# A change to a kernel

A Trainium2 kernel in Tile for eight cores. Each change is traced through the code before it is run; then its result is given, and at the end why.

## The inputs

From the reference program:

~~~python
D_MODEL = 1024
BATCH = 1
SEQ = 512
DEPTH = 2
CHUNK = 64
N_A_LAYERS = DEPTH // 2
N_B_LAYERS = DEPTH - N_A_LAYERS
EPS = 1e-6
RET_HEADS = 4
RET_DK = D_MODEL // RET_HEADS
RET_DV = 2 * RET_DK
RET_QK = RET_HEADS * RET_DK
RET_V = RET_HEADS * RET_DV
RET_IN = 2 * RET_QK + 2 * RET_V
ROPE_BASE = 10000.0
DIFF_HEAD_DIM = 64
DIFF_HEADS = D_MODEL // (2 * DIFF_HEAD_DIM)
DIFF_QK = DIFF_HEADS * 2 * DIFF_HEAD_DIM
DIFF_V = DIFF_HEADS * 2 * DIFF_HEAD_DIM
Q_BLOCK = 128
N_GROUPS = 4
EXPERTS_PER_GROUP = 4
N_EXPERTS = N_GROUPS * EXPERTS_PER_GROUP
TOP_K_IN_GROUP = 2
EXPERT_HIDDEN = D_MODEL
ROUTE_BLOCK = 128
kernel_name = 'yoco_retention_diffattn_hmoe_adaln'
_drawn_inputs = setup_float32
def setup_float32(seed: int = 0) -> dict:
    key = jax.random.key(0)
    ks = jax.random.split(key, 32)
    f32 = jnp.float32
    D = D_MODEL
    def nrm(k, shape, fan_in):
        return jax.random.normal(k, shape, f32) * (fan_in ** -0.5)
    def gain(k, shape):
        return 1.0 + 0.02 * jax.random.normal(k, shape, f32)
    def small(k, shape):
        return 0.01 * jax.random.normal(k, shape, f32)
    return {
        'x': jax.random.normal(ks[0], (BATCH, SEQ, D), f32),
        'c': jax.random.normal(ks[1], (BATCH, D), f32),
        'ada_w': nrm(ks[2], (DEPTH, D, 6 * D), D),
        'ada_b': small(ks[3], (DEPTH, 6 * D)),
        'norm_mix': gain(ks[4], (DEPTH, D)),
        'norm_ffn': gain(ks[5], (DEPTH, D)),
        'ret_w_in': nrm(ks[6], (N_A_LAYERS, D, RET_IN), D),
        'ret_gn': gain(ks[7], (N_A_LAYERS, RET_V)),
        'ret_w_out': nrm(ks[8], (N_A_LAYERS, RET_V, D), RET_V),
        'kv_ada_w': nrm(ks[9], (D, 2 * D), D),
        'kv_ada_b': small(ks[10], (2 * D,)),
        'kv_norm': gain(ks[11], (D,)),
        'kv_w': nrm(ks[12], (D, DIFF_QK + DIFF_V), D),
        'k_norm': gain(ks[13], (DIFF_HEAD_DIM,)),
        'diff_w_q': nrm(ks[14], (N_B_LAYERS, D, DIFF_QK), D),
        'q_norm': gain(ks[15], (N_B_LAYERS, DIFF_HEAD_DIM)),
        'diff_lam': 0.1 * jax.random.normal(ks[16], (N_B_LAYERS, 4, DIFF_HEAD_DIM), f32),
        'diff_subln': gain(ks[17], (N_B_LAYERS, 2 * DIFF_HEAD_DIM)),
        'diff_w_out': nrm(ks[18], (N_B_LAYERS, DIFF_V, D), DIFF_V),
        'moe_w_group': nrm(ks[19], (DEPTH, D, N_GROUPS), D),
        'moe_b_group': small(ks[20], (DEPTH, N_GROUPS)),
        'moe_w_expert': nrm(ks[21], (DEPTH, D, N_EXPERTS), D),
        'moe_b_expert': small(ks[22], (DEPTH, N_EXPERTS)),
        'moe_w1': nrm(ks[23], (DEPTH, N_EXPERTS, D, EXPERT_HIDDEN), D),
        'moe_w3': nrm(ks[24], (DEPTH, N_EXPERTS, D, EXPERT_HIDDEN), D),
        'moe_w2': nrm(ks[25], (DEPTH, N_EXPERTS, EXPERT_HIDDEN, D), EXPERT_HIDDEN),
    }
def setup_float32(seed=0):
    import zlib
    import numpy as np
    out = dict(_drawn_inputs(seed))
    spreads = {}
    factors = {'kv_ada_b': 3.821,
     'kv_norm': 6.432,
     'k_norm': 6.265,
     'q_norm': 8.0,
     'diff_lam': 2.876,
     'diff_subln': 4.726,
     'moe_b_group': 3.62,
     'moe_b_expert': 3.964}
    for name, (base, spread) in spreads.items():
        noise = np.random.default_rng([zlib.crc32(name.encode()), seed]).standard_normal(out[name].shape)
        drawn = base * np.exp(spread * noise) if base else spread * noise
        out[name] = jnp.asarray(drawn.astype(out[name].dtype))
    for name, factor in factors.items():
        out[name] = (out[name] * factor).astype(out[name].dtype)
    return out
def setup_inputs():
    return {k: jnp.asarray(v).astype(jnp.bfloat16) for k, v in setup_float32(0).items()}
~~~

## The kernel

This version passes the check below. Parts that the changes do not touch are left out, as marked.

~~~python
import math
import numpy as np
from concourse import mybir
import concourse.bass as bass
from concourse.kernels.custom_comms import mesh
G = [list(range(8))]
F32 = mybir.dt.float32
F16 = mybir.dt.float16
BF = mybir.dt.bfloat16
ALU = mybir.AluOpType
ACT = mybir.ActivationFunctionType
AX = mybir.AxisListType
EPS = 1e-6
D = 1024
T = 512
LI = 0.8 - 0.6 * math.exp(-0.3)
# ... lines 17 to 31 left out
def kernel(tc, ins, outs):
# ... lines 33 to 38 left out
    blk = np.zeros((128, 128), np.float32)
# ... lines 40 to 51 left out
    pid = nc.sync.partition_id()
    head = (pid >> 1) & 3
    V, S, PE, GP, SY = nc.vector, nc.scalar, nc.tensor, nc.gpsimd, nc.sync
    from contextlib import ExitStack
    es = ExitStack()
    K = es.enter_context(tc.sbuf_pool(name="K", bufs=1))
# ... lines 58 to 62 left out
    SY.dma_start(out=crow[:], in_=ins["c"][0].rearrange("(k p) -> k p", p=128))
    id32 = K.tile([128, 128], F32, name="id32")
    S.dma_start(out=id32[:], in_=id_d[:, :])
    W = {}
    WN = ["w1a", "w3a", "w1b", "w3b", "w2a", "w2b"]
    def wtile(nm, l):
        W[nm] = K.tile([128, 8, D], BF, name=nm + l, tag=nm)
        return W[nm]
    vh = pid & 1
    def wload(nm, l):
        src = ins["moe_" + nm[:2]]
        t = W[nm][:].rearrange("p k f -> p (k f)").rearrange("p (g f) -> p g f", g=2)
        for gg in range(2):
            e = head + 4 * (gg + (2 if nm[2] == "b" else 0))
            for q in range(2):
                if nm[1] == "2":
                    SY.dma_start(out=t[:, gg, 2048 * q:2048 * q + 2048].rearrange("p (k f) -> p k f", k=2),
                                 in_=src[l, bass.ds(e, 1), bass.ds(vh * 512 + 256 * q, 256), :].rearrange("a (k p) f -> p (a k) f", p=128))
                else:
                    SY.dma_start(out=t[:, gg, 2048 * q:2048 * q + 2048].rearrange("p (k f) -> p k f", k=4),
                                 in_=src[l, bass.ds(e, 1), 512 * q:512 * q + 512, bass.ds(vh * 512, 512)].rearrange("a (k p) f -> p (a k) f", p=128))
# ... lines 84 to 89 left out
    E1f = E1[:].rearrange("p k f -> p (k f)")
    wq, wk, wv, wg = (E1f[:, i * 2048:(i + 1) * 2048].rearrange("p (k f) -> p k f", k=8) for i in range(4))
    wB1 = wtile("w3b", "e")
    ada_w, ada_b = ins["ada_w"], ins["ada_b"]
    awv = [ada_w[l].rearrange("(k p) f -> p k f", p=128) for l in range(2)]
    kvav = ins["kv_ada_w"].rearrange("(k p) f -> p k f", p=128)
    SY.dma_start(out=wA, in_=awv[0][:, :, bass.ds(pid * 256, 256)])
    bA = K.tile([2, 128], BF, name="bA")
    SY.dma_start(out=bA[:], in_=ada_b[0:1, bass.ds(pid * 256, 256)].rearrange("a (j p) -> (a j) p", p=128))
    xs = K.tile([128, 4, D], BF, name="xs", tag="hk")
    for c in range(4):
        SY.dma_start(out=xs[:, c, :], in_=ins["x"][0, c * 128:(c + 1) * 128, :])
# ... lines 102 to 107 stand in the diff
    cos, sin, dec = E3[:, 4, :], E3[:, 5, :], E3[:, 6, :]
    id16 = K.tile([128, 128], F16, name="id16")
    V.tensor_copy(id16[:], id32[:])
    one1 = K.tile([1, 128], F32, name="one1")
    V.memset(one1[:], 1.0)
    mh = K.tile([128, 1], F32, name="mh")
    V.memset(mh[:], -0.5)
    epsc = K.tile([128, 1], F32, name="epsc")
    V.memset(epsc[:], EPS)
# ... lines 117 to 120 left out
    SAB = K.tile([128, 240], F16, name="SAB")
    V.memset(SAB[:], 0.0)
    def warm(n, out, rhs):
        for _ in range(n):
            PE.matmul(out, wz[:], rhs, start=True, stop=True)
    onesb = K.tile([128, 128], BF, name="onesb")
    V.memset(onesb[:], 1.0)
    def rsq(t, n):
        V.tensor_scalar(t, t, 1.0 / n, EPS, ALU.mult, ALU.add)
        GP.tensor_tensor(t, t, mh[0:t.shape[0], :].to_broadcast(list(t.shape)), ALU.pow)
    xcur = K.tile([128, T], F32, name="xcur")
    I16 = mybir.dt.int16
    pouti = K.tile([128, 4, 1026], I16, name="pout")
    pout = pouti[:].bitcast(F16)
    def a2a(dst, src):
        mesh.tile_mesh_alltoall_device(tc, dst, src, "R (S p) c f -> S (R p) c f", sizes=dict(c=4, p=16), replica_groups=G)
    def a2a_y(dst, src):
        mesh.tile_mesh_alltoall_device(tc, dst, src, "R (S p) c f -> S (c p) R f", sizes=dict(c=4, p=16), replica_groups=G)
    def ag(dst, src):
        mesh.tile_mesh_allgather_device(tc, dst, src, "R (h p) f -> S (R p) h f", sizes=dict(h=8, p=16), replica_groups=G)
    def ag_w(dst, src):
        mesh.tile_mesh_allgather_device(tc, dst, src, "R (c p) f -> S (R p) c f", sizes=dict(c=4, p=16), replica_groups=G)
    def own_rstd(nm, x, junk, pf):
        ss = K.tile([128, 1], F32, name=nm)
        S.activation(junk, x, ACT.Square, accum_out=ss[:])
        PE.matmul(pf, fold32, ss[:], start=True, stop=True)
        V.tensor_scalar(ss[:], pf, EPS, None, ALU.add)
# ... lines 148 to 176 stand in the diff
        S.copy(hT32[:].rearrange("p k t -> p (k t)"), pt)
        V.scalar_tensor_tensor(hw, xa, ss[:], rows[("sh2", l)][:], ALU.mult, ALU.add)
        hall = K.tile([128, 8, T], F16, name="hall%d" % l, tag="x16")
        ag(hall[:], hw)
        wr32, br32 = RC[l]
        pl = pw_[0:64, 0:20]
        for k in range(8):
            PE.matmul(pl, hT32[:, k % 4, 64 * (k // 4):64 * (k // 4) + 64], wr32[:, k, :], start=(k == 0), stop=(k == 7))
        lg = K.tile([64, 20], F32, name="lg%d" % l)
# ... lines 186 to 191 stand in the diff
    hT = K.tile([128, 8, T], F16, name="hT", tag="hT")
    colA = K.tile([128, 16], F32, name="colA")
    nmT = K.tile([128, 8], F32, name="nmT")
    a1 = K.tile([128, 8], F32, name="a1")
    ada0 = DR.tile([8, 4, 128], F32, name="ada0")
    ada1 = DR.tile([8, 8, 128], F32, name="ada1")
    def ada(AP, wt, bt, nb, tg):
# ... lines 199 to 203 left out
        V.tensor_reduce(ac[:], pa[:], AX.X, ALU.add)
        pr = AP.tile([nb, 128], F32, name="pr", tag=tg)
        PE.transpose(pr[:], ac[:], id32[:])
        rw = (K if nb == 8 else R).tile([nb, 128], F32, name="rw%d" % nb)
        V.tensor_tensor(rw[:], pr[:], bt[:], ALU.add)
        return rw
    with tc.psum_pool(name="AP", bufs=1) as AP:
        ca = R.tile([8, 128], F32, name="ca")
# ... lines 212 to 217 left out
        gA = R.tile([16, 128], F32, name="gA")
        mesh.tile_mesh_allgather_device(tc, gA[:], rA[:], "R j f -> S (R j) f", replica_groups=G)
        nm32 = R.tile([8, 128], F32, name="nm32")
        V.tensor_copy(nm32[:], nmr[:])
        pn = AP.tile([128, 8], F32, name="pn", tag="pc")
        PE.transpose(pn[:], nm32[:], id32[0:8, 0:8])
        V.tensor_copy(nmT[:], pn[:])
        ss = K.tile([128, 4], F32, name="ss")
        for c in range(4):
            jk = R.tile([128, D], F32, name="jk", tag=("sT", "o2")[c % 2])
            if c % 2:
# ... lines 229 to 240 stand in the diff
        pts = []
        for k in range(8):
            if k % 2 == 0:
                pt2 = AP.tile([128, 2, T], F16, name="pt%d" % k)
            for c in range(4):
                PE.transpose(pt2[:, k % 2, c * 128:(c + 1) * 128], x16[:, c, k * 128:(k + 1) * 128], id16[:])
            pts.append(pt2[:, k % 2, :])
        pg = AP.tile([128, 16], F32, name="pg", tag="pc")
        PE.transpose(pg[:], gA[:], id32[0:16, 0:16])
        V.tensor_copy(colA[:], pg[:])
# ... lines 251 to 257 stand in the diff
        pwm = AP.tile([128, T], F32, name="pwm", tag="pa")
        warm(5, pwm[:], hT[:, 0, :])
    rows = {}
    def load_row(l, n, dep=None):
        i = ["g1", "sh2", "sc2", "g2"].index(n)
        if (n, l) in (("g1", 0), ("g2", 0), ("g2", 1)):
            t = K.tile([128, D], F32, name="%s_%d" % (n, l), tag="g")
# ... lines 265 to 288 left out
                                 in_=ada1[r, j:j + n_, :].rearrange("j f -> (j f)").partition_broadcast(64))
                    b += n_
        rows[(n, l)] = t
        if n == "sc2":
            nf = K.tile([128, T], BF, name="nf%d" % l, tag="nf")
            for h in range(2):
# ... lines 295 to 303 stand in the diff
    GP.tensor_copy(wv[0:16, 0, 0:4], gA[:, 0:4])
    GP.tensor_copy(wg[0:16, 0, 0:4], gA[:, 0:4])
    SY.dma_start(out=cos, in_=cos_d[:, :])
    SY.dma_start(out=sin, in_=sin_d[:, :])
    SY.dma_start(out=wv, in_=win[:, :, bass.ds(pid * 256 + 2048, 256)])
    SY.dma_start(out=wB0, in_=awv[0][:, :, bass.ds(pid * 512 + 2048, 512)])
    bB0 = K.tile([4, 128], BF, name="bB0")
    SY.dma_start(out=bB0[:], in_=ada_b[0:1, bass.ds(pid * 512 + 2048, 512)].rearrange("a (j p) -> (a j) p", p=128))
    SY.dma_start(out=wg, in_=win[:, :, bass.ds(pid * 256 + 4096, 256)])
    gnr = K.tile([2, 128], BF, name="gnr")
    SY.dma_start(out=gnr[:], in_=ins["ret_gn"][0:1, bass.ds(pid * 256, 256)].rearrange("a (j p) -> (a j) p", p=128))
    SY.dma_start(out=dec, in_=dec_d[bass.ds(head, 1), :, :].rearrange("a p f -> (a p) f"))
    SY.dma_start(out=wo, in_=ins["ret_w_out"][0, bass.ds(pid * 256, 256), :].rearrange("(j p) f -> p j f", p=128))
    bB1 = K.tile([8, 128], BF, name="bB1")
# ... lines 318 to 328 stand in the diff
            SY.dma_start(out=xo16[64 * h + 16 * c:64 * h + 16 * c + 16, :],
                         in_=ins["x"][0, bass.ds(pid * 16 + c * 128, 16), 512 * h:512 * h + 512])
# ... lines 331 to 336 stand in the diff
            SY.dma_start(out=wr[:, l, :, 4:20], in_=ins["moe_w_expert"][l].rearrange("(k p) f -> p k f", p=128))
# ... lines 338 to 350 stand in the diff
    router_consts()
# ... lines 352 to 362 stand in the diff
        pgn = RP.tile([128, 2], F32, name="pgn", tag="ss")
        PE.transpose(pgn[:], gn32[:], id32[0:2, 0:2])
        gnT = K.tile([128, 2], F32, name="gnT")
        V.tensor_copy(gnT[:], pgn[:])
        qk = {}
        for nm, w in (("q", wq), ("k", wk)):
            ps = []
            for j in range(2):
                p = RP.tile([128, T], F32, name="p%d" % j, tag="p%d" % j)
                for k in range(8):
                    PE.matmul(p[:], w[:, k, j * 128:(j + 1) * 128], hT[:, k, :], start=(k == 0), stop=(k == 7))
                ps.append(p)
            r = R.tile([128, 2, T], F16, name=nm + "r")
            t1, t2, t3, t4 = (E3[:, i, :] for i in range(4))
            V.tensor_tensor(t1, ps[0][:], cos, ALU.mult)
            V.tensor_tensor(t2, ps[1][:], sin, ALU.mult)
            GP.tensor_tensor(r[:, 0, :], t1, t2, ALU.subtract)
            V.tensor_tensor(t3, ps[1][:], cos, ALU.mult)
            V.tensor_tensor(t4, ps[0][:], sin, ALU.mult)
            GP.tensor_tensor(r[:, 1, :], t3, t4, ALU.add)
            qk[nm] = r
        rB0 = ada(RP, wB0, bB0, 4, "ss")
        mesh.tile_mesh_allgather_device(tc, ada0[:], rB0[:], "R j f -> S R j f", replica_groups=G)
        late_early_loads()
        v16 = R.tile([128, 4, 256], F16, name="v16")
        for c in range(4):
            p = RP.tile([128, 256], F32, name="pv", tag="p%d" % (c % 2))
            for k in range(8):
                PE.matmul(p[:], hT[:, k, c * 128:(c + 1) * 128], wv[:, k, :], start=(k == 0), stop=(k == 7))
# ... lines 392 to 402 left out
        sT = R.tile([128, 4, T], F16, name="sT")
        for m in range(4):
            n = T - 128 * m
            p = RP.tile([128, T], F32, name="psc", tag="p2")
            for j in range(2):
                PE.matmul(p[:, 0:n], qk["k"][:, j, m * 128:(m + 1) * 128], qk["q"][:, j, m * 128:T], start=(j == 0), stop=(j == 1))
            V.tensor_tensor(sT[:, m, 0:n], p[:, 0:n], dec[:, 0:n], ALU.mult)
        yT = R.tile([128, 2, T], F16, name="yT", tag="kr")
        o2 = R.tile([128, 2, T], BF, name="o2")
        for j in range(2):
            p = RP.tile([128, T], F32, name="po", tag="p%d" % j)
            for m in range(4):
                PE.matmul(p[:, m * 128:T], v16[:, m, j * 128:(j + 1) * 128], sT[:, m, 0:T - 128 * m], start=(m == 0), stop=(m == 3))
            S.activation(o2[:, j, :], p[:], ACT.Square)
            V.scalar_tensor_tensor(yT[:, j, :], p[:], gnT[:, j:j + 1], gs[:, j, :], ALU.mult, ALU.mult)
        pss = RP.tile([128, 4], F32, name="pss", tag="ss")
# ... lines 419 to 421 left out
        V.tensor_copy(pouti[:, :, 1024:1026].bitcast(F32), pss[:].rearrange("p (c o) -> p c o", o=1))
        for c in range(4):
            for hf in range(2):
                p = RP.tile([128, T], F32, name="pw", tag="p%d" % hf)
                for j in range(2):
                    PE.matmul(p[:], yT[:, j, c * 128:(c + 1) * 128], wog[:, j, hf * 512:(hf + 1) * 512], start=(j == 0), stop=(j == 1))
                if hf == 0:
# ... lines 429 to 455 stand in the diff
        dg = K.tile([128, 4, 240], F16, name="dg")
        GP.memset(dg[:], 0.0)
        for h in range(4):
            V.tensor_scalar(dg[:, h, 112:128], SAB[:, 112:128], s4[:, h:h + 1], None, ALU.mult)
        for hf in range(2):
            for h in range(4):
                PE.matmul(pz[:], dg[:, h, 112 - 64 * hf - 16 * h:240 - 64 * hf - 16 * h], rb[:, h, hf * 512:(hf + 1) * 512], start=False, stop=(hf == 1 and h == 3))
        pf = RP.tile([128, 1], F32, name="pfm", tag="ss")
        pt_ = RP.tile([128, T], F32, name="ptm", tag="p1")
        pl_ = RP.tile([128, 20], F32, name="plm", tag="ss")
        hall0, lg0 = ffn_in(0, pz[:], pf[:], pt_[:], pl_, None, True)
# ... lines 467 to 469 left out
    def after_w0(dep):
        for nm in ("w1b", "w3b", "w2a", "w2b"):
            gate(wtile(nm, "0"), dep)
            wload(nm, 0)
    def mid0(dep):
# ... lines 475 to 477 left out
        mesh.tile_mesh_allgather_device(tc, ada1[:], rc[:], "R j f -> S R j f", replica_groups=G)
        env["L1"] = l1_prep(nc, ins, K, SY, V, S, PE, GP, ada1, id32, pid, blk, dep)
# ... lines 480 to 483 left out
    def after_w1(dep):
        for nm in ("w2a", "w2b"):
            gate(wtile(nm, "1"), dep)
            wload(nm, 1)
    env = dict(locals())
    moe(env, 0)
    wq, wk, wv, mc, qn32, _, mk, on, sub, nlam, l1_post = env["L1"]
    with tc.sbuf_pool(name="T1", bufs=1) as R, tc.psum_pool(name="QP", bufs=2) as RP:
# ... lines 492 to 498 stand in the diff
            if nm == "w2b":
                wo = wtile(nm, "o")
                gate(wo, x16[:, 0, 0:4])
                for q in range(4):
                    SY.dma_start(out=wo[:, 2 * q:2 * q + 2, :], in_=ins["diff_w_out"][0, 256 * q:256 * q + 256, :].rearrange("(k p) f -> p k f", p=128))
                continue
            t = wtile(nm, "1")
            gate(t, x16[:, 0, 0:4])
            wload(nm, 1)
        hT = K.tile([128, 8, T], F16, name="hT1", tag="hT")
        hk = K.tile([128, 8, T], F16, name="hk", tag="hk")
        for k in range(8):
            pt = RP.tile([128, T], F16, name="pt1", tag="p%d" % (k % 2))
            for c in range(4):
                PE.transpose(pt[:, c * 128:(c + 1) * 128], x16[:, (k // 4) * 4 + c, (k % 4) * 128:(k % 4 + 1) * 128], id16[:])
            if k in (1, 5):
                V.tensor_scalar(hk[:, k, :], pt[:], mc[:, 2, k:k + 1], mc[:, 3, k:k + 1], ALU.mult, ALU.add)
# ... lines 516 to 541 stand in the diff
            for k in range(8):
# ... lines 543 to 568 stand in the diff
            aT = R.tile([128, T], F16, name="aT", tag="aT", bufs=2)
            S.copy(aT[:, 0:n], pt[:, 0:n])
            po = RP.tile([128, 128], F32, name="po1", tag="p1")
            for j in range(i + 1):
# ... lines 573 to 594 stand in the diff
        for r in range(8):
            PE.transpose(pt[:, r, :], yb[:, r, :], id16[0:64, 0:64])
        V.tensor_copy(yT[:, :, 64:128], pt[:])
        p = RP.tile([128, T], F32, name="pz1", tag="p1")
# ... lines 599 to 605 stand in the diff
        pt_ = RP.tile([128, T], F32, name="ptm1", tag="p0")
        pl_ = RP.tile([128, 20], F32, name="plm1", tag="p2")
        env["hall1"], env["lg1"] = ffn_in(1, xcur[:], pf[:], pt_[:], pl_, None, False)
        load_row(1, "g2")
    moe(env, 1)
    ob = env["ob"]
    og = K.tile([128, 8, T], BF, name="og", tag="x16")
    ag(og[:], ob[:])
    for h in range(2):
        (SY, S)[h].dma_start(out=outs[0][0, :, h * T:(h + 1) * T].rearrange("(c q) d -> q c d", q=128), in_=og[:, 4 * h:4 * h + 4, :])
    es.close()
def l1_prep(nc, ins, K, SY, V, S, PE, GP, ada1, id32, pid, blk, dep):
    wq = K.tile([128, 8, 128], BF, name="wq1")
    wk = K.tile([128, 8, 128], BF, name="wk1")
    wv = K.tile([128, 8, 128], BF, name="wv1")
    adT = K.tile([32, 128], F32, name="adT")
    nr = K.tile([16, 128], BF, name="nr")
    GP.tensor_copy(nr[:, 0:4], dep[0:16, :])
    SY.dma_start(out=nr[0:8, :], in_=ins["norm_mix"][1].rearrange("(k p) -> k p", p=128))
    SY.dma_start(out=nr[8:16, :], in_=ins["kv_norm"].rearrange("(k p) -> k p", p=128))
    qn = K.tile([128, 2], BF, name="qn")
    GP.tensor_copy(qn[:], dep[:, 0:2])
    for hf in range(2):
        SY.dma_start(out=qn[hf * 64:(hf + 1) * 64, 0:1], in_=ins["q_norm"][0].rearrange("(p o) -> p o", o=1))
        SY.dma_start(out=qn[hf * 64:(hf + 1) * 64, 1:2], in_=ins["k_norm"].rearrange("(p o) -> p o", o=1))
    lamt = K.tile([128, 4, 64], BF, name="lamt")
    GP.tensor_copy(lamt[:, 0, 0:4], dep)
    SY.dma_start(out=lamt[:], in_=ins["diff_lam"][0].partition_broadcast(128))
    sub = K.tile([128, 128], BF, name="sub")
    SY.dma_start(out=sub[:], in_=ins["diff_subln"][0].partition_broadcast(128))
    kvw = ins["kv_w"].rearrange("(k p) f -> p k f", p=128)
    mk = K.tile([1, 128], BF, name="mk")
    GP.memset(mk[:], 0.0)
    GP.memset(mk[:, 0:64], -1e30)
    on = K.tile([1, T], BF, name="on")
    GP.memset(on[:], 0.0)
    GP.memset(on[:, T - 64:T], 1.0)
    if True:
        SY.dma_start(out=adT[0:4, :], in_=ada1[1, 2:6, :])
        SY.dma_start(out=adT[4:8, :], in_=ada1[2, 0:4, :])
        SY.dma_start(out=adT[8:14, :], in_=ada1[0, 0:6, :])
        SY.dma_start(out=adT[14:16, :], in_=ada1[1, 0:2, :])
# ... lines 648 to 650 left out
        SY.dma_start(out=wq[:], in_=ins["diff_w_q"][0].rearrange("(k p) f -> p k f", p=128)[:, :, bass.ds(pid * 128, 128)])
        SY.dma_start(out=wk[:], in_=kvw[:, :, bass.ds(pid * 128, 128)])
        SY.dma_start(out=wv[:], in_=kvw[:, :, bass.ds(pid * 128 + 1024, 128)])
    def post(RP, dep):
        pad = RP.tile([128, 32], F32, name="pad", tag="p0")
# ... lines 656 to 659 left out
        GP.tensor_copy(qn32[:], dep[:, 0:2])
        GP.tensor_copy(lp[:, 0, 0:4], dep)
        V.tensor_copy(nr32[:], nr[:])
        p = RP.tile([128, 16], F32, name="pnr", tag="p1")
# ... lines 664 to 666 left out
        for i in range(2):
            V.scalar_tensor_tensor(mc[:, 2 * i, :], pad[:, 16 * i:16 * i + 8], 1.0, nrc[:, 8 * i:8 * i + 8], ALU.add, ALU.mult)
            V.tensor_copy(mc[:, 2 * i + 1, :], pad[:, 16 * i + 8:16 * i + 16])
        V.tensor_scalar(qn32[:, 0:1], qn[:, 0:1], 0.125, None, ALU.mult)
        V.tensor_copy(qn32[:, 1:2], qn[:, 1:2])
        V.tensor_tensor(lp[:], lamt[:, 0:4:2, :], lamt[:, 1:4:2, :], ALU.mult)
        ls = K.tile([128, 2], F32, name="ls")
        V.tensor_reduce(ls[:], lp[:], AX.X, ALU.add)
# ... lines 675 to 684 stand in the diff
    trib, iot, iop, sel = RC["c"]
    I32 = mybir.dt.int32
    ET = mybir.EngineType
    with tc.sbuf_pool(name="M%d" % l, bufs=1) as M, tc.psum_pool(name="MP%d" % l, bufs=1) as MP:
# ... lines 689 to 694 stand in the diff
        gs = M.tile([64, 1], F32, name="gs")
        S.activation(ge[:], lg[:, 0:4], ACT.Exp, bias=gm[:], accum_out=gs[:])
        mk = M.tile([64, 4], F32, name="mk")
        V.tensor_scalar(mk[:], lg[:, 0:4], gm[:], 0.0, ALU.add, ALU.is_ge)
        V.tensor_scalar(mk[:], mk[:], -1.0, 1e30, ALU.add, ALU.mult)
        em = M.tile([64, 16], F32, name="em")
        V.tensor_tensor(em[:].rearrange("p (g e) -> p g e", e=4), lg[:, 4:20].rearrange("p (g e) -> p g e", e=4),
                        mk[:].unsqueeze(2).to_broadcast([64, 4, 4]), ALU.add)
# ... lines 703 to 706 left out
        S.activation(w12[:, 1:2], w12[:, 1:2], ACT.Exp)
        dn = M.tile([64, 1], F32, name="dn")
        V.tensor_scalar(dn[:], w12[:, 1:2], 1.0, gs[:], ALU.add, ALU.mult)
        V.reciprocal(w12[:, 0:1], dn[:])
        V.tensor_tensor(w12[:, 1:2], w12[:, 1:2], w12[:, 0:1], ALU.mult)
        W1 = M.tile([64, 16], F32, name="W1")
        V.tensor_scalar(W1[:], em[:], m8[:, 1:2], w12[:, 1:2], ALU.is_equal, ALU.mult)
        W0 = M.tile([64, 16], F32, name="W0")
        V.tensor_scalar(W0[:], em[:], m8[:, 0:1], w12[:, 0:1], ALU.is_equal, ALU.mult)
        wt = M.tile([64, 16], F16, name="wt")
        V.tensor_tensor(wt[:], W0[:], W1[:], ALU.add)
# ... lines 718 to 728 stand in the diff
        V.tensor_reduce(w4[:], ws[:], AX.X, ALU.add)
        mb = M.tile([128, 4, 4], BF, name="mb")
        V.tensor_scalar(mb[:], w4[:], 0.0, None, ALU.is_gt)
        pos = pm[0][:, 0:16].rearrange("p (c e) -> p c e", e=4)
        cnt = pm[1][:, 0:4]
# ... lines 734 to 737 left out
        PE.matmul(pos, trib[:], mb[:], start=True, stop=False)
        for c in range(3):
            PE.matmul(pos[:, c + 1:4, :], onesb[:], mb[:, c:c + 1, :].to_broadcast([128, 3 - c, 4]), start=False, stop=(c == 2))
        s1 = M.tile([128, 4, 2], F32, name="s1")
        s1b = M.tile([128, 4, 2], F32, name="s1b")
        V.scalar_tensor_tensor(s1[:], pos[:, :, 1:4:2], 1.0, mb[:, :, 1:4:2], ALU.add, ALU.mult)
        V.scalar_tensor_tensor(s1b[:], pos[:, :, 0:4:2], -512.0, mb[:, :, 0:4:2], ALU.add, ALU.mult)
        V.tensor_tensor(s1[:], s1[:], s1b[:], ALU.subtract)
# ... lines 746 to 752 stand in the diff
        Bb = M.tile([128, 4], F32, name="Bb")
        GP.tensor_tensor(nA[:], c4[:, 0:1], c4[:, 1:2], ALU.add)
        GP.tensor_copy(Bb[:, 0:1], c4[:, 0:1])
        GP.tensor_tensor(Bb[:, 2:3], nA[:], c4[:, 2:3], ALU.add)
        GP.tensor_scalar(Bb[:, 1:4:2], Bb[:, 0:4:2], 1.0, None, ALU.add)
        GP.tensor_scalar(ci[:, 4:6], c4[0:1, 0:4:2], -1.0, 512.0, ALU.mult, ALU.add)
        GP.tensor_copy(ci[:, 6:7], nA[0:1, :])
        cs = M.tile([128, 4, 4], F32, name="cs")
        bcB = Bb[:].unsqueeze(1).to_broadcast([128, 4, 4])
        V.tensor_tensor(cs[:, :, 0:4:2], bcB[:, :, 0:4:2], pos[:, :, 0:4:2], ALU.subtract)
        V.tensor_tensor(cs[:, :, 1:4:2], bcB[:, :, 1:4:2], pos[:, :, 1:4:2], ALU.add)
        V.tensor_tensor(cs[:], cs[:], mb[:], ALU.mult)
        s16 = M.tile([128, 2, 4], F16, name="s16")
        with nc.allow_low_precision(reason="one nonzero term; exact in fp16"):
            V.tensor_reduce(s16[:, 0, :], cs[:], AX.X, ALU.add)
            V.tensor_reduce(s16[:, 1, :], w4[:], AX.X, ALU.add)
# ... lines 769 to 773 left out
        def widths(i):
            rgs = vload(ET.PE, i, i + 2, 1)
            for j in (i, i + 1):
                sr = PE.shape_register(j)
                PE.move_shape([sr], [[(1 if j % 2 else -1, rgs[j - i])]])
                srs.append(sr)
        def wv(nm, g):
            t = W[nm + "ab"[g // 2]][:].rearrange("p k f -> p (k f)").rearrange("p (g f) -> p g f", g=2)[:, g % 2, :]
            return t.rearrange("p (k f) -> p k f", f=D if nm == "w2" else 512)
        for i in (0, 2):
            (full,) = vload(ET.Pool, i, i + 1, 1)
            with tc.If(full > 511):
                for n in ("w1", "w3", "w2"):
                    GP.tensor_copy(wv(n, i + 1), wv(n, i))
        def side(ap, g):
            return (ap[..., 0:512] if g % 2 else ap[..., 511::-1]).shape_from_register(srs[g])
        yE = K.tile([128, 2, 8 * T], F16, name="yE%d" % l, tag="rbx")
        yT = yE[:, 0, :].rearrange("p (k t) -> p k t", k=4)
        ysl = yE[:, 1, :].rearrange("p (h s d) -> p h s d", h=2, s=4)
        xA = K.tile([128, 8, T], BF, name="xT%d" % l, tag="hk")
        xB = env["pouti"][:].rearrange("p c f -> p (c f)")[:, 0:4096].bitcast(BF).rearrange("p (k t) -> p k t", k=8)
        xT = [xA[:], xB]
        xlo = [yE[:, i, :].bitcast(BF).rearrange("p (k t) -> p k t", k=8) for i in range(2)]
        for sp in range(2):
            widths(2 * sp)
            for k2 in range(4):
                p2 = sbp[(4 * sp + k2) % 3]
                for kk in range(2):
                    k = 2 * k2 + kk
                    p = p2[:, kk * T:kk * T + T]
                    for g in (2 * sp, 2 * sp + 1):
                        for c in range(4):
                            PE.matmul(side(p, g), hall[:, (k // 4) * 4 + c, (k % 4) * 128:(k % 4 + 1) * 128], side(P[:, c, sp, :], g), start=(c == 0), stop=(c == 3))
                dst = xT[sp][:, 2 * k2:2 * k2 + 2, :]
                src = p2[:].rearrange("p (k t) -> p k t", k=2)
                if k2 % 2 or l == 0:
                    S.copy(dst, src)
                else:
                    V.tensor_copy(dst, src)
# ... lines 813 to 825 stand in the diff
                p2 = sbp[(2 + st) % 3]
                pa, pb = p2[:, 0:T], p2[:, T:2 * T]
                for wn, p in (("w1", pa), ("w3", pb)):
                    for g in (2 * sp, 2 * sp + 1):
                        w = wv(wn, g)
                        xs = [xT[sp], xlo[sp]] if l == 0 else [xT[sp]]
                        for k in range(8):
# ... lines 833 to 838 stand in the diff
                if sp == 1:
                    V.scalar_tensor_tensor(PT[:, m, :], pm[0][:], iop[:, m:m + 1], wbc[:], ALU.is_equal, ALU.mult)
        offs = {}
        for nm, E in (("V", ET.DVE), ("S", ET.Activation)):
            offs[nm] = vload(E, 4, 7, 0)
        def down(hf):
            for m in range(4):
                for sp in range(2):
                    p = sbp[(2 * m + sp + 1) % 2]
                    for g in (2 * sp, 2 * sp + 1):
                        w = wv("w2", g)
                        mm = 4 * hf + m
                        o = p[:, 512:1024] if g % 2 else p[:, 511::-1]
                        for k in range(4):
                            PE.matmul(o.shape_from_register(srs[g]), w[:, k, mm * 128:(mm + 1) * 128], side(hid[:, k, sp, :], g), start=(k == 0), stop=(k == 3))
                    of = offs["VS"[m % 2]]
                    dst = yT[:, m, bass.ds(of[2], 512)] if sp else yT[:, m, 0:512]
                    src = p[:, bass.ds(of[sp], 512)]
                    if m % 2:
                        S.copy(dst, src)
                    else:
                        V.tensor_copy(dst, src)
        def tr(hf):
            for st in range(4):
                p = pm[st // 2][:].bitcast(F16).rearrange("p (s f) -> p s f", s=2)
                for m in range(4):
                    PE.transpose(p[:, st % 2, m * 128:(m + 1) * 128], yT[:, m, st * 128:(st + 1) * 128], id16[:])
                if st == 1:
# ... lines 867 to 869 left out
        def comb(hf):
            for c2 in range(2):
                p2 = sbp[2 if hf == 0 else 2 - c2]
# ... lines 873 to 890 left out
        SAB = env["SAB"]
        PE.matmul(p, id32[:], xcur[:], start=True, stop=False)
        for hf, rr in ((0, r0), (1, r1)):
            for q in range(4):
                PE.matmul(p, SAB[:, 112 - 64 * hf - 16 * q:240 - 64 * hf - 16 * q], rr[:, q, :], start=False, stop=(hf == 1 and q == 3))
        if l == 0:
            jk = M.tile([128, T], F32, name="jk1", tag="sa", bufs=2)
            ss = env["own_rstd"]("ss1", p, jk[:], pm[1][:, 0:1])
            xn = M.tile([128, T], F16, name="xn1")
            V.tensor_scalar(xn[:], p, ss[:], None, ALU.mult)
            env["x16b"] = K.tile([128, 8, T], F16, name="x16b", tag="x16")
# ... lines 902 to 909 left out
~~~

## The check

Each version is built for the chip and then run in the instruction-level simulator with its race detector on. The run must end, and the outputs must be finite and agree with the reference within bounds. A version can fail by a data race, a semaphore race, a deadlock, NaN or inf, wrong values, a read of memory that it has not written, or a refusal by the build. The simulator fills memory that was never written with NaN and refuses most reads of bytes that still belong to an earlier tile. Tile gives a tile its slot at its first write; tiles of one tag take their slots in the order in which the code first writes them, while other ready work may be reordered; a deadlock over slots is found when the kernel is built.

## Change 1, to the kernel above

~~~diff
--- before.py
+++ after.py
@@ -102,6 +102,7 @@
     nmr = K.tile([8, 128], BF, name="nmr")
     S.dma_start(out=nmr[:], in_=ins["norm_mix"][0].rearrange("(k p) -> k p", p=128))
     win = ins["ret_w_in"][0].rearrange("(k p) f -> p k f", p=128)
+    SY.dma_start(out=wq, in_=win[:, :, bass.ds(head * 256, 256)])
     T0cm = tc.sbuf_pool(name="T0", bufs=1)
     R = T0cm.__enter__()
     E3 = K.tile([128, 8, T], F32, name="E3", tag="rbx")
@@ -148,29 +149,30 @@
         GP.tensor_tensor(ss[:], ss[:], mh[:], ALU.pow)
         return ss
     CB = {}
+    env_ = {}
     def router_bias(l, pt, pl, st):
         wr32, br32 = RC[l]
         sh = rows[("sh2", l)]
         for k in range(4):
             PE.transpose(pt[:, k * 128:(k + 1) * 128], sh[:, k * 128:(k + 1) * 128], id32[:])
-        V.tensor_copy(st, pt)
+        S.copy(st, pt)
         for k in range(8):
             o = 128 * (k % 4) + 64 * (k // 4)
             PE.matmul(pl, st[:, o:o + 64], wr32[:, k, :], start=(k == 0), stop=False)
         PE.matmul(pl, one1[:, 0:64], br32, start=False, stop=True)
         CB[l] = K.tile([64, 20], F32, name="cb%d" % l)
-        V.tensor_copy(CB[l][:], pl)
+        S.copy(CB[l][:], pl)
     def ffn_in(l, x, pf, pt, pw_, rhs, copy):
         HB = K.tile([128, 3, T], F16, name="HB%d" % l, tag="hT")
         xa = HB[:, 0:2, :].rearrange("p a f -> p (a f)").bitcast(F32)
         hw = HB[:, 2, :]
         ss = K.tile([128, 1], F32, name="ssm%d" % l)
         jk = K.tile([128, T], F32, name="jkm%d" % l, tag="ac8")
+        S.activation(jk[:], x, ACT.Square, accum_out=ss[:])
         V.tensor_tensor(xa, x, rows[("sc2", l)][:], ALU.mult)
-        S.activation(jk[:], x, ACT.Square, accum_out=ss[:])
+        PE.matmul(pf, fold32, ss[:], start=True, stop=True)
         for k in range(4):
             PE.transpose(pt[:, k * 128:(k + 1) * 128], xa[:, k * 128:(k + 1) * 128], id32[:])
-        PE.matmul(pf, fold32, ss[:], start=True, stop=True)
         V.tensor_scalar(ss[:], pf, EPS, None, ALU.add)
         GP.tensor_tensor(ss[:], ss[:], mh[:], ALU.pow)
         hT32 = K.tile([128, 4, 128], F32, name="hT32%d" % l, tag="sh2x")
@@ -186,6 +188,7 @@
         V.scalar_tensor_tensor(lg[:], pl, ss[0:64, :], CB[l][:], ALU.mult, ALU.add)
         if copy:
             S.copy(xcur[:], x)
+        env_["hw%d" % l] = hw
         return hall, lg
     cT = K.tile([128, 8, 2], F16, name="cT")
     x16 = K.tile([128, 4, D], F16, name="x16", tag="x16")
@@ -229,12 +232,16 @@
                 S.activation(jk[:], xs[:, c, :], ACT.Square, accum_out=ss[:, c:c + 1])
             else:
                 V.tensor_tensor_reduce(jk[:], xs[:, c, :], xs[:, c, :], 1.0, 0.0, ALU.mult, ALU.add, ss[:, c:c + 1])
-        rsq(ss[:], D)
+        rsq(ss[:, 0:3], D)
+        rsq(ss[:, 3:4], D)
         pw0 = AP.tile([128, T], F32, name="pw0", tag="pa")
         for _ in range(8):
             PE.matmul(pw0[:], wz[:].bitcast(BF), xs[:, 3, 0:512], start=True, stop=True)
         for c in range(4):
-            if c == 1:
+            if c == 3:
+                S.activation(x16[:, c, 0:512], xs[:, c, 0:512], ACT.Copy, scale=ss[:, c:c + 1])
+                V.tensor_scalar(x16[:, c, 512:1024], xs[:, c, 512:1024], ss[:, c:c + 1], None, ALU.mult)
+            elif c == 5:
                 S.activation(x16[:, c, :], xs[:, c, :], ACT.Copy, scale=ss[:, c:c + 1])
             else:
                 V.tensor_scalar(x16[:, c, :], xs[:, c, :], ss[:, c:c + 1], None, ALU.mult)
@@ -251,7 +258,7 @@
         V.tensor_scalar(a1[:], colA[:, 8:16], 1.0, None, ALU.add)
         V.tensor_tensor(a1[:], a1[:], nmT[:], ALU.mult)
         for k in range(8):
-            if k % 2:
+            if k in (1, 4, 7):
                 S.activation(hT[:, k, :], pts[k], ACT.Identity, scale=a1[:, k:k + 1], bias=colA[:, k:k + 1])
             else:
                 V.tensor_scalar(hT[:, k, :], pts[k], a1[:, k:k + 1], colA[:, k:k + 1], ALU.mult, ALU.add)
@@ -295,9 +302,7 @@
                 SY.dma_start(out=nf[64 * h:64 * h + 64, :], in_=ins["norm_ffn"][l, 512 * h:512 * h + 512].partition_broadcast(64))
             GP.tensor_tensor(t[:], t[:], nf[:], ALU.mult)
             GP.tensor_tensor(t[:], t[:], nf[:], ALU.add)
-    for i_ in range(2):
-        GP.tensor_copy(E1f[0:16, 2048 * i_:2048 * i_ + 4], gA[:, 0:4])
-    SY.dma_start(out=wq, in_=win[:, :, bass.ds(head * 256, 256)])
+    GP.tensor_copy(wk[0:16, 0, 0:4], gA[:, 0:4])
     SY.dma_start(out=wk, in_=win[:, :, bass.ds(head * 256 + 1024, 256)])
     GP.tensor_copy(E3[0:16, 4, 0:4], gA[:, 0:4])
     GP.tensor_copy(E3[0:16, 5, 0:4], gA[:, 0:4])
@@ -318,11 +323,11 @@
     SY.dma_start(out=bB1[0:6, :], in_=ada_b[1:2, bass.ds(pid * 768, 768)].rearrange("a (j p) -> (a j) p", p=128))
     SY.dma_start(out=bB1[6:8, :], in_=ins["kv_ada_b"][bass.ds(pid * 256, 256)].rearrange("(j p) -> j p", p=128))
     ct = K.tile([128, 780], F32, name="ct")
+    GP.tensor_copy(ct[0:16, 0:4], gA[:, 0:4])
     SY.dma_start(out=ct[:], in_=c_d[:, :])
     fold32, foldr, blk, tri = (ct[:, 128 * i:128 * i + 128] for i in range(4))
     iop = ct[:, 512:516]
     iot = ct[:, 516:772].bitcast(F16)
-    V.tensor_copy(SAB[:, 112:128], ct[:, 772:780].bitcast(F16))
     xo16 = R.tile([128, T], BF, name="xo16")
     for h in range(2):
         for c in range(4):
@@ -331,6 +336,8 @@
     RC = {}
     def router_consts():
         wr = K.tile([128, 2, 8, 20], BF, name="wr")
+        GP.tensor_copy(wr[0:16, 0, 0, 0:4], gA[:, 0:4])
+        GP.tensor_copy(wr[0:16, 1, 0, 0:4], gA[:, 0:4])
         br = K.tile([1, 2, 20], BF, name="br")
         for l in range(2):
             SY.dma_start(out=wr[:, l, :, 0:4], in_=ins["moe_w_group"][l].rearrange("(k p) f -> p k f", p=128))
@@ -338,13 +345,16 @@
         SY.dma_start(out=br[:, :, 0:4], in_=ins["moe_b_group"][:, :].unsqueeze(0))
         SY.dma_start(out=br[:, :, 4:20], in_=ins["moe_b_expert"][:, :].unsqueeze(0))
         wr32 = K.tile([128, 2, 8, 20], F32, name="wr32")
-        GP.tensor_copy(wr32[:], wr[:])
         br32 = K.tile([1, 2, 20], F32, name="br32")
-        GP.tensor_copy(br32[:], br[:])
         for l in range(2):
             RC[l] = (wr32[:, l, :, :], br32[:, l, :])
         trib = K.tile([128, 128], BF, name="trib")
-        GP.tensor_copy(trib[:], tri)
+        def casts():
+            GP.tensor_copy(wr32[:], wr[:])
+            GP.tensor_copy(br32[:], br[:])
+            GP.tensor_copy(trib[:], tri)
+            V.tensor_copy(SAB[:, 112:128], ct[:, 772:780].bitcast(F16))
+        RC["casts"] = casts
         sel = K.tile([128, 4], F16, name="sel")
         SY.dma_start(out=sel[:], in_=sel_d[bass.ds(pid, 1), :, :].rearrange("a p f -> (a p) f"))
         RC["c"] = (trib, iot, iop, sel)
@@ -352,11 +362,11 @@
     def late_early_loads():
         for n in ("g1", "sh2", "sc2"):
             load_row(0, n)
+        SY.dma_start(out=wB1[:, :, 0:768], in_=awv[1][:, :, bass.ds(pid * 768, 768)])
+        SY.dma_start(out=wB1[:, :, 768:1024], in_=kvav[:, :, bass.ds(pid * 256, 256)])
         wtile("w1a", "0")
         gate(W["w1a"], gA[:, 0:4])
         wload("w1a", 0)
-        SY.dma_start(out=wB1[:, :, 0:768], in_=awv[1][:, :, bass.ds(pid * 768, 768)])
-        SY.dma_start(out=wB1[:, :, 768:1024], in_=kvav[:, :, bass.ds(pid * 256, 256)])
     with tc.psum_pool(name="RP", bufs=2) as RP:
         gn32 = R.tile([2, 128], F32, name="gn32")
         V.tensor_copy(gn32[:], gnr[:])
@@ -429,27 +439,29 @@
                     V.tensor_copy(pout[:, c, 0:512], p[:])
                 else:
                     S.copy(pout[:, c, 512:1024], p[:])
+        RC["casts"]()
+        V.tensor_copy(xcur[:], xo16[:])
+        rbi = K.tile([128, 4, 1026], I16, name="rb", tag="rbx")
+        rb = rbi[:].bitcast(F16)
+        a2a(rbi[:], pouti[:])
         rB1 = ada(RP, wB1, bB1, 8, "ss")
-        V.tensor_copy(xcur[:], xo16[:])
         pt_ = RP.tile([128, T], F32, name="ptb", tag="p2")
         pl_ = RP.tile([64, 20], F32, name="plb", tag="ss")
         st_ = R.tile([128, T], F32, name="stb", tag="sT")
         router_bias(0, pt_[:], pl_[:], st_[:])
-        rbi = K.tile([128, 4, 1026], I16, name="rb", tag="rbx")
-        rb = rbi[:].bitcast(F16)
-        a2a(rbi[:], pouti[:])
         for nm in ("w3a",):
             gate(wtile(nm, "0"), rb[:, 0, 0:4])
             wload(nm, 0)
         load_row(0, "g2", rb[:, 0, 0:4])
         pwm = RP.tile([128, T], F32, name="pwm", tag="p2")
-        warm(13, pwm[:], pout[:, 3, 512:1024])
         pz = RP.tile([128, T], F32, name="pz", tag="p0")
         PE.matmul(pz[:], id32[:], xcur[:], start=True, stop=False)
+        warm(5, pwm[:], pout[:, 3, 512:1024])
         sq = K.tile([128, 4], F32, name="sq")
         V.tensor_copy(sq[:].rearrange("p (r o) -> p r o", o=1), rbi[:, :, 1024:1026].bitcast(F32))
         pf = RP.tile([128, 4], F32, name="pf", tag="ss")
         PE.matmul(pf[:], foldr, sq[:], start=True, stop=True)
+        warm(4, pwm[:], rb[:, 3, 0:512])
         s4 = K.tile([128, 4], F32, name="s4")
         V.tensor_scalar(s4[:], pf[:], 1.0 / 512, EPS, ALU.mult, ALU.add)
         GP.tensor_tensor(s4[:], s4[:], mh[:].to_broadcast([128, 4]), ALU.pow)
@@ -492,7 +504,7 @@
         x16, xn = env["x16b"], env["xn"]
         l1_post(RP, xn[:, 0:4])
         pwm = RP.tile([128, T], F32, name="pwm", tag="p3")
-        warm(9, pwm[:], xn[:])
+        warm(7, pwm[:], xn[:])
         for n in ("g1", "sh2", "sc2"):
             load_row(1, n)
         for nm in ("w1a", "w3a", "w2b", "w1b"):
@@ -516,26 +528,27 @@
             else:
                 S.activation(hk[:, k, :], pt[:], ACT.Identity, scale=mc[:, 2, k:k + 1], bias=mc[:, 3, k:k + 1])
             V.tensor_scalar(hT[:, k, :], pt[:], mc[:, 0, k:k + 1], mc[:, 1, k:k + 1], ALU.mult, ALU.add)
+        blkb = K.tile([128, 128], BF, name="blkb")
+        GP.tensor_copy(blkb[:], blk)
         qkT = {}
         pqs, p2s = [], []
-        rq = R.tile([128, 2, T], F32, name="rq")
+        dmy = R.tile([1, 1], F32, name="dmy")
+        S.activation(dmy[:], epsc[0:1, :], ACT.Sqrt)
         for i, (w, h) in enumerate(((wq, hT), (wk, hk))):
             p = RP.tile([128, T], F32, name="pq", tag="p0")
             for k in range(8):
                 PE.matmul(p[:], w[:, k, :], h[:, k, :], start=(k == 0), stop=(k == 7))
-            q2 = R.tile([128, T], F32, name="q2", tag="q2", bufs=2)
+            q2 = R.tile([128, T], BF, name="q2")
             S.activation(q2[:], p[:], ACT.Square)
             p2 = RP.tile([128, T], F32, name="pq2", tag="p1")
-            PE.matmul(p2[:], blk, q2[:], start=True, stop=True)
-            pqs.append(p)
-            p2s.append(p2)
-        for i in range(2):
-            S.activation(rq[:, i, :], p2s[i][:], ACT.Ln, scale=1.0 / 64, bias=epsc[:])
-        S.activation(rq[:], rq[:], ACT.Exp, scale=-0.5)
-        for i, nm in enumerate("qk"):
-            o = R.tile([128, T], F16, name=nm + "T")
-            V.scalar_tensor_tensor(o[:], pqs[i][:], qn32[:, i:i + 1], rq[:, i, :], ALU.mult, ALU.mult)
-            qkT[nm] = o
+            PE.matmul(p2[:], blkb[:], q2[:], start=True, stop=True)
+            rq = R.tile([128, T], F32, name="rq%d" % i)
+            S.activation(rq[:], p2[:], ACT.Sqrt, scale=1.0 / 64, bias=epsc[:])
+            o = R.tile([128, T], F16, name="qk"[i] + "T")
+            V.reciprocal(rq[:], rq[:])
+            V.scalar_tensor_tensor(o[:], p[:], qn32[:, i:i + 1], rq[:], ALU.mult, ALU.mult)
+            qkT["qk"[i]] = o
+        S.activation(dmy[:], epsc[0:1, :], ACT.Exp)
         v16 = R.tile([128, 4, 128], F16, name="v1")
         for c in range(4):
             p = RP.tile([128, 128], F32, name="pv1", tag="p%d" % (2 + c % 2))
@@ -543,26 +556,30 @@
                 PE.matmul(p[:], hk[:, k, c * 128:(c + 1) * 128], wv[:, k, :], start=(k == 0), stop=(k == 7))
             S.copy(v16[:, c, :], p[:])
         y16 = R.tile([128, 4, 128], F16, name="y16")
-        for i in range(4):
+        es_, sms = {}, {}
+        for i in (3, 2, 1, 0):
             n = 128 * (i + 1)
-            es_, iv = [], []
+            sm = R.tile([128, 2], F32, name="sm%d" % i)
             for t in range(2):
                 p = RP.tile([128, T], F32, name="psx", tag="p%d" % (2 + t))
                 pl = slice(64 * t, 64 * t + 64)
                 PE.matmul(p[:, 0:n], qkT["q"][pl, i * 128:(i + 1) * 128], qkT["k"][pl, 0:n], start=True, stop=False)
-                PE.matmul(p[:, 0:n], mk[:], on[:, T - n:T], start=False, stop=True)
+                PE.matmul(p[:, n - 64:n], mk[:], on[:, T - 64:T], start=False, stop=True)
                 mx = R.tile([128, 1], F32, name="mx", tag="mx", bufs=4)
                 V.tensor_reduce(mx[:], p[:, 0:n], AX.X, ALU.max, negate=True)
-                e = R.tile([128, T], F16, name="e", tag="e", bufs=4)
-                sm = R.tile([128, 1], F32, name="sm", tag="sm", bufs=4)
-                S.activation(e[:, 0:n], p[:, 0:n], ACT.Exp, bias=mx[:], accum_out=sm[:])
-                V.reciprocal(sm[:], sm[:])
-                es_.append(e)
-                iv.append(sm)
-            V.tensor_tensor(iv[1][:], iv[1][:], nlam[:], ALU.mult)
-            V.tensor_scalar(es_[1][:, 0:n], es_[1][:, 0:n], iv[1][:], None, ALU.mult)
+                e = R.tile([128, n], F16, name="e%d%d" % (i, t))
+                S.activation(e[:], p[:, 0:n], ACT.Exp, bias=mx[:], accum_out=sm[:, t:t + 1])
+                es_[i, t] = e
+            sms[i] = sm
+        for i in (3, 2, 1, 0):
+            n = 128 * (i + 1)
+            sm = sms[i]
+            iv = R.tile([128, 2], F32, name="iv", tag="iv", bufs=2)
+            V.reciprocal(iv[:], sm[:])
+            rr = R.tile([128, 1], F32, name="rr", tag="rr", bufs=2)
+            V.scalar_tensor_tensor(rr[:], sm[:, 0:1], iv[:, 1:2], nlam[:], ALU.mult, ALU.mult)
             a = R.tile([128, T], F16, name="a", tag="a", bufs=2)
-            V.scalar_tensor_tensor(a[:, 0:n], es_[0][:, 0:n], iv[0][:], es_[1][:, 0:n], ALU.mult, ALU.add)
+            V.scalar_tensor_tensor(a[:, 0:n], es_[i, 1][:], rr[:], es_[i, 0][:], ALU.mult, ALU.add)
             pt = RP.tile([128, T], F16, name="pta", tag="p0")
             for j in range(i + 1):
                 PE.transpose(pt[:, j * 128:(j + 1) * 128], a[:, j * 128:(j + 1) * 128], id16[:])
@@ -573,22 +590,17 @@
                 PE.matmul(po[:], aT[:, j * 128:(j + 1) * 128], v16[:, j, :], start=(j == 0), stop=(j == i))
             so = R.tile([128, 1], F32, name="so", tag="so", bufs=2)
             jo = R.tile([128, 128], F32, name="jo", tag="jo", bufs=2)
-            S.activation(jo[:], po[:], ACT.Square, accum_out=so[:])
+            S.activation(jo[:], po[:], ACT.Square, scale=iv[:, 0:1], accum_out=so[:])
             V.tensor_scalar(so[:], so[:], 1.0 / 128, EPS, ALU.mult, ALU.add)
             GP.tensor_tensor(so[:], so[:], mh[:], ALU.pow)
-            V.tensor_scalar(so[:], so[:], 1.0 - LI, None, ALU.mult)
+            V.tensor_tensor(so[:], so[:], iv[:, 0:1], ALU.mult)
             V.scalar_tensor_tensor(y16[:, i, :], po[:], so[:], sub[:], ALU.mult, ALU.mult)
         yb = K.tile([64, 8, 128], F16, name="yb", tag="rbx")
         a2a_y(yb[:], y16[:])
         gate(wtile("w3b", "1"), yb[:, 0, 0:4])
         wload("w3b", 1)
         pwm = RP.tile([128, T], F32, name="pwm", tag="p3")
-        pt_ = RP.tile([128, T], F32, name="ptb1", tag="p0")
-        pl_ = RP.tile([64, 20], F32, name="plb1", tag="p2")
-        st_ = R.tile([128, T], F32, name="stb1", tag="q2", bufs=2)
-        router_bias(1, pt_[:], pl_[:], st_[:])
-        warm(2, pwm[:], aT[:])
-        warm(3, pwm[:], y16[:].rearrange("p c f -> p (c f)"))
+        warm(8, pwm[:], aT[:, 0:1].to_broadcast([128, T]))
         yT = R.tile([128, 8, 192], F16, name="yT1")
         GP.memset(yT[:], 0.0)
         pt = RP.tile([128, 8, 64], F16, name="pty", tag="p0")
@@ -599,7 +611,11 @@
         for hf in range(2):
             for r in range(8):
                 PE.matmul(p[:], yT[:, r, 64 - 64 * hf:192 - 64 * hf], wo[:, r, hf * 512:(hf + 1) * 512], start=(hf == 0 and r == 0), stop=(hf == 1 and r == 7))
-        t1 = R.tile([128, T], F32, name="tz1", tag="q2", bufs=2)
+        pt_ = RP.tile([128, T], F32, name="ptb1", tag="p0")
+        pl_ = RP.tile([64, 20], F32, name="plb1", tag="p2")
+        st_ = R.tile([128, T], F32, name="stb1", tag="rq0")
+        router_bias(1, pt_[:], pl_[:], st_[:])
+        t1 = R.tile([128, T], F32, name="tz1", tag="rq1")
         V.tensor_tensor(t1[:], p[:], rows[("g1", 1)][:], ALU.mult)
         V.tensor_tensor(xcur[:], xcur[:], t1[:], ALU.add)
         pf = RP.tile([128, 1], F32, name="pfm1", tag="p2")
@@ -675,10 +691,12 @@
         S.activation(ls[:], ls[:], ACT.Exp)
         V.tensor_tensor(nlam[:], ls[:, 1:2], ls[:, 0:1], ALU.subtract)
         V.tensor_scalar(nlam[:], nlam[:], -LI, None, ALU.add)
+        GP.tensor_scalar(subs[:], sub[:], 1.0 - LI, None, ALU.mult)
     mc = K.tile([128, 4, 8], F32, name="mc")
     qn32 = K.tile([128, 2], F32, name="qn32")
+    subs = K.tile([128, 128], F32, name="subs")
     nlam = K.tile([128, 1], F32, name="nlam")
-    return wq, wk, wv, mc, qn32, blk, mk, on, sub, nlam, post
+    return wq, wk, wv, mc, qn32, blk, mk, on, subs, nlam, post
 def moe(env, l):
     (tc, nc, ins, K, W, rows, RC, xcur, id32, id16, onesb, one1, rsq, ag, a2a, pout, V, S, PE, GP, SY) = (
         env[n] for n in "tc nc ins K W rows RC xcur id32 id16 onesb one1 rsq ag a2a pout V S PE GP SY".split())
@@ -689,6 +707,12 @@
         pm = [MP.tile([128, T], F32, name="pm%d" % i) for i in range(2)]
         hall, lg = env["hall%d" % l], env["lg%d" % l]
         env["after_h%d" % l](hall[:, 0, 0:4])
+        sbp = [MP.tile([128, 2 * T], F32, name="sb%d" % i) for i in range(3)]
+        hw = env["env_"]["hw%d" % l]
+        for i in range(6):
+            env["warm"](2 if i < 3 else 1, sbp[i % 3][:, 0:T], hw)
+            if i < 3:
+                env["warm"](1, sbp[i][:, T:2 * T], hw)
         gm = M.tile([64, 1], F32, name="gm")
         V.tensor_reduce(gm[:], lg[:, 0:4], AX.X, ALU.max, negate=True)
         ge = M.tile([64, 4], F32, name="ge")
@@ -718,11 +742,6 @@
         wall = M.tile([128, 4, 16], F16, name="wall")
         env["ag_w"](wall[:], wt[:])
         env["after_w%d" % l](wall[:, 0, 0:4])
-        sbp = [MP.tile([128, 2 * T], F32, name="sb%d" % i) for i in range(3)]
-        for i in range(5):
-            env["warm"](2 if i < 3 else 1, sbp[i % 3][:, 0:T], hall[:, 0, 0:T])
-            if i < 3:
-                env["warm"](1, sbp[i][:, T:2 * T], hall[:, 0, 0:T])
         ws = M.tile([128, 4, 4, 4], F16, name="ws")
         V.tensor_tensor(ws[:], wall[:].rearrange("p c (g e) -> p c g e", e=4), sel[:].unsqueeze(1).unsqueeze(1).to_broadcast([128, 4, 4, 4]), ALU.mult)
         w4 = M.tile([128, 4, 4], F32, name="w4")
@@ -746,7 +765,7 @@
         P = M.tile([128, 4, 2, T], BF, name="P", tag="P")
         for sp in range(2):
             for c in range(4):
-                V.tensor_scalar(P[:, c, sp, :], iot, s1[:, c, sp:sp + 1], None, ALU.is_equal)
+                (GP if sp and c > 1 else V).tensor_scalar(P[:, c, sp, :], iot, s1[:, c, sp:sp + 1], None, ALU.is_equal)
         c4 = M.tile([128, 4], F32, name="c4")
         V.tensor_copy(c4[:], cnt)
         nA = M.tile([128, 1], F32, name="nA")
@@ -813,13 +832,9 @@
                 if l == 0:
                     V.tensor_tensor(xlo[sp][:, 2 * k2:2 * k2 + 2, :], src, dst, ALU.subtract)
         env["mid%d" % l](xA[:, 7, 0:4])
-        for i in range(2):
-            for c in range(4):
-                PE.matmul(pm[i][:, c * 128:(c + 1) * 128], s16[:, i, c:c + 1].to_broadcast([128, 128]), id16[:], start=True, stop=True)
         hid = K.tile([128, 4, 2, T], BF, name="hid%d" % l, tag="hT")
         PT = M.tile([128, 4, T], F16, name="PT")
         wbc = M.tile([128, T], F32, name="wbc", tag="hw")
-        S.copy(wbc[:], pm[1][:])
         for sp in range(2):
             for m in range(4):
                 st = sp * 4 + m
@@ -833,6 +848,11 @@
                             for xi, xx in enumerate(xs):
                                 PE.matmul(side(p, g), w[:, k, m * 128:(m + 1) * 128], side(xx[:, k, :], g),
                                           start=(k == 0 and xi == 0), stop=(k == 7 and xi == len(xs) - 1))
+                if st == 3:
+                    for i in range(2):
+                        for c in range(4):
+                            PE.matmul(pm[i][:, c * 128:(c + 1) * 128], s16[:, i, c:c + 1].to_broadcast([128, 128]), id16[:], start=True, stop=True)
+                    S.copy(wbc[:], pm[1][:])
                 sa = M.tile([128, T], F32, name="sa", tag="sa", bufs=2)
                 S.activation(sa[:], pa, ACT.Silu)
                 V.tensor_tensor(hid[:, m, sp, :], sa[:], pb, ALU.mult)
~~~

### Trace

1. Hunks in order.
 - `wq` load moves up, ungated.
 - `env_` is added; `router_bias` evacuates on S; `ffn_in` puts Square first and `pf` before the transposes, and stores `hw`.
 - `rsq` is split over `ss[:, 0:3]` and `ss[:, 3:4]`; `x16` chunk 3 is halved between S and V; `hT` columns 1, 4, 7 go to S.
 - The E1f gate becomes a `wk` gate; gates are added on `ct` and `wr`.
 - Casts and the SAB copy go into `casts()`; the `wB1` load precedes `w1a`.
 - The `a2a` precedes `ada(RP, wB1...)`; warm counts change.
 - Layer 1: bf16 `q2`/`blkb`, Sqrt plus reciprocal, narrow mask, reversed loop, unnormalised softmax, `subs`; `router_bias(1)` comes after `pz1`; tags rq0/rq1.
 - moe: `sbp` and its warms come earlier with `hw`; two `P` blocks go to GP; the `pm`/`wbc` matmuls move to `st == 3`.

2. Early `wq`. Does anything else write E1f[:, 0:2048]? The remaining gate is `GP.tensor_copy(wk[0:16, 0, 0:4], gA[:, 0:4])`, and `wk` is columns 2048 to 4095, so it is disjoint. `wq` and `win` are bound above the new line. The allocation of E1 is among lines left out. The printed part shows a plain full write of `wq` before its matmuls.

3. `ct`. The gate writes `ct[0:16, 0:4]`, then the DMA overwrites all of `ct[:]`: a WAW that Tile orders. The `wr` gates touch [0:16, l, 0, 0:4], later covered by the `wr[:, l, :, 0:4]` loads. Both gates cast F32 to their tile's dtype on GP in SBUF.

4. `casts()`. Who reads `wr32`, `br32`, `trib` or SAB[:, 112:128] before it runs? `RC[l]` only makes views. The first matmul on `wr32` is in `router_bias(0)`, below `RC["casts"]()`. `dg` reads SAB after `s4`, also below. `trib` is read in moe. The zero memset of SAB comes first on V. The writers precede the readers in code, so Tile records true RAW edges.

5. `ffn_in`. `ss` is written by the Square's `accum_out`, then read by the `pf` matmul, in that order. `pf` and `pt` have different tags (ss/p1 in layer 0, p2/p0 in layer 1). S and V both read `x` in PSUM in layer 0; Tile serializes the same bank. `hw` is stored after its write.

6. Startup arithmetic. `mh[0:128, :].to_broadcast([128, 3])` and `[128, 1]` fit the split `rsq`. For `x16`, c=0, 1, 2 go to V; c=3 is split at 512; `c == 5` is never taken. All 1024 columns of every chunk are written. The `hT` split covers k=0..7 once each.

7. Moved `a2a`. `rbi` takes tag rbx after E3. The last E3 reader is `dec` in the `sT` loop, well above. `pouti` is filled by the hf loop and the I16 tail copy. The only collective moving past printed code is this one, and its order is the same on every core. The ring of `ss` and `p2` tiles keeps its code order (ada's, ptb, plb, then pwm). The warms sit between `pz` start and its accumulation: is the open group harmed? `pwm` is tag p2 and `pf` tag ss, while `pz` is tag p0 and a full bank, so no `first_mm` clears its bits. `rb[:, 3, 0:512]` is F16 data from the a2a.

8. q/k norm. Default tags follow the name, as the former `nm + "T"` pair, both live at bufs=1, requires. So `q2` has one slot: the second Square waits for the first `p2` matmul, which depends on nothing later, so no cycle. `blkb` and `q2` are both bf16. The value is 1/sqrt(sum/64 + eps), the same function as exp(-0.5 ln). `dmy` is written twice and read by nobody; its input `epsc` is memset. The bf16 rounding of squares, averaged over 64 terms, shifts the norm by about 1e-4. With norms scaled by 8 and 6.3 the logits have a spread near 50, so an exponent moves by about 0.01 to 0.02, like the existing F16 rounding of q and k. It adds some risk of a route flip, but nothing systematic.

9. Mask. Old: `on[:, T - n:T]`, ones only in the last 64 columns. New: `p[:, n - 64:n]` with `on[:, T - 64:T]`, all ones. i=3 masks 448:512; i=0 masks 64:128. The omitted columns formerly added 0. With start=False it adds where the first matmul set the bits: the PSUM page of the Trainium skill says such a matmul accumulates where the bit is set. The t=1 score matmul uses rows 64 to 127 and the mask row 0, in one bank: different row tiles. The PSUM page warns of such writes, of one tiling mode, raising a collision. The pair and its order are the old ones; the mask's free extent shrinks, and Tile leaves two TensorE writes in queue order. This is not a new pairing.

10. Softmax. Each pass writes `sm[:, 0:1]` and `sm[:, 1:2]` by `accum_out`, then `iv = 1/sm`. `rr = sm0*iv1*nlam`, `a = e1*rr + e0`, which is sm0 times the old `a`. Then Square with scale `iv0` restores the true square; `so = rstd*iv0`; `y = po*so*subs`, with `subs = sub*(1-LI)`. Equal algebra. Can `a` overflow F16? Each sm is at least about 1 and at most 512, so `rr` stays in the hundreds at most, below 65504.

11. Slots there. `e%d%d` are eight unique tiles (5120 B against 4096), `sm%d` four. First pass: `psx` on p2/p3, two slots each, freed by the Exp. `mx` has four slots, each freed by its Exp. Second pass: `iv` and `rr` have two slots, freed within their own iteration. `nlam` and `subs` are written in `l1_post`, called earlier; both tiles are created before `post` runs. No cycle. T1 shrinks: `q2` goes 4096 to 1024, the rq total stays at 4096. K grows by `blkb` 256 and `subs` 512; the K total cannot be formed from the printed lines.

12. Last `aT`. The loop now ends with i=0, where only `aT[:, 0:n]` with n=128 is written. Does the warm read the rest? The new operand is `aT[:, 0:1].to_broadcast([128, T])`, one written column repeated. The old whole-tile read would have failed here; this one stays inside.

13. `router_bias(1)` after `pz1`. p0 order: pta, pty, ptb1, ptm1. p2 order: plb1, pfm1, plm1, two slots: plm1 needs plb1 or pfm1 free, and plb1 is released by `S.copy(CB...)`, which waits only on PE work already issued. `pz1` holds p1 untouched. `stb1` reuses rq0 and `tz1` rq1, with the same shape, long after their readers. CB[1] precedes `ffn_in(1)`.

14. moe warms. PSUM: `pm` 2 banks plus `sbp` 3 times 2, exactly 8, as before. `hw` is a slice of HB (tag hT); the next hT tile is `hid`, first written after these reads, so its slot waits for them. The `env_` dict is shared by reference, so `hw1` exists before `moe(env, 1)`. The rhs is F16, 512 columns. `sbp` is later restarted with start=True.

15. `P` on GP: for sp=1, c=2 and 3, `tensor_scalar` from SBUF `iot` and F32 scalar `s1`, bf16 SBUF output. No PSUM operand, so GP's limit is respected. Is_equal with a pointer scalar is an ordinary elementwise op there; the Trainium skill does not say otherwise or list it. Integers to 512 are exact in F16. The matmuls on `P` wait for both engines through Tile.

16. `pm`/`wbc` at `st == 3`. `pm[0]`, `pm[1]` earlier hold `pos` and `cnt`; all printed readers of those are V work above. First use of the new values: `PT` at sp==1, st=4, after st==3. `wbc` is copied on S before that. Loop variables `i` and `c` there collide with nothing live; `p`, `pa`, `pb` are untouched. `tr` reuses `pm` later, after `PT`.

17. Weighing. No certain fault was met. The riskiest new access is the warm on `aT` after the reversed loop, closed by `aT[:, 0:1].to_broadcast([128, T])`. Residual doubts are the bf16 squares' effect on layer 1 routing, 768 B more in K, and the GP compare. The forecast is a pass.

Verdict before the run: it passes the check (chance of passing: 80 in 100).

### Result

The version passed the check.

## Why change 1 passed

A near version read memory that it had not written, or went out of bounds:

~~~text
concourse.bass_interp.WorkerFailure: Worker process crashed during simulation: 1 (exit code 1), 2 (exit code 1), 3 (exit code 1), 4 (exit code 1), 5 (exit code 1), 6 (exit code 1), 7 (exit code 1), 8 (exit code 1)
Worker 1 raised RuntimeError: Attempt to read data for sbuf tensor aT_2375 (id: 223) accessed memory that's potentially conflicting with
- sa_1739 (line 857, id: 151)
- aT_2333 (line 586, id: 211)
(The other workers' errors are in this exception's `raised`, and on stderr.)
~~~

From that version to this one (the hunks that bear on the fault; one other is left out):

~~~diff
--- before.py
+++ after.py
@@ -601,5 +601,5 @@
         wload("w3b", 1)
         pwm = RP.tile([128, T], F32, name="pwm", tag="p3")
-        warm(8, pwm[:], aT[:])
+        warm(8, pwm[:], aT[:, 0:1].to_broadcast([128, T]))
         yT = R.tile([128, 8, 192], F16, name="yT1")
         GP.memset(yT[:], 0.0)
~~~

The easiest place to break was the warm-up read of `aT` after the attention loop was reversed. The loop is now `for i in (3, 2, 1, 0)`, so the last `aT` comes from i=0, where n=128 and `S.copy(aT[:, 0:n], pt[:, 0:n])` writes only columns 0 to 127 of 512. In the kernel before the change the last trip was i=3 with n=512, so a whole-tile read of `aT` was covered; that order protected the old `warm(2, pwm[:], aT[:])`.

The near version kept the reversed order but read `aT[:]`. Its message reports a read of `aT_2375` whose memory still conflicts with `sa_1739` and `aT_2333`: columns 128 to 511 of the slot still belonged to an `sa` tile of the MoE pool and an earlier `aT`. The rule, from the message and the check's text, is that most reads of bytes that still belong to an earlier tile are refused, this matmul's among them.

This version reads `aT[:, 0:1].to_broadcast([128, T])`: column 0, written by the copy, repeated 512 times. The result goes only to the scratch `pwm`, so the values do not matter. The one other hunk between the two versions is not printed here; the message points to the read of `aT` alone.

The trace in hindsight. Step 12 decided it: n=128 on the last trip, and one written column repeated.

Step 10 draws a limit that its argument does not give in "Each sm is at least about 1 and at most 512, so `rr` stays in the hundreds at most". `rr` is sm0·nlam/sm1, so it also carries |nlam|. The code sets `nlam` to a difference of two exponentials minus LI (about 0.356), which is not bounded by 1, so the stated limit does not follow from the sums. The pass shows no overflow for these inputs only.

Steps 2 and 7 rested partly on left-out lines. The pass settles, in the build and the simulator and for these inputs, the doubts on K space, bf16 squares and the GP compare.

To carry over. When a loop that writes a varying width of a tile is reversed, recompute what its last trip wrote and check every read of that tile after the loop against that width.
